# A change to a kernel

A Trainium2 kernel in raw Bass. Each change is traced through the code before it is run; then its result is given, and at the end why.

## The inputs

From the reference program:

~~~python
D_MODEL = 1024
BATCH = 1
SEQ = 512
DEPTH = 2
CHUNK = 64
REC_CHUNK = 16
Q_BLOCK = 128
N_MEM = 256
EPS = 1e-6
MASK_VALUE = -1e30
LB_FLOOR = 1e-30
MLA_HEADS = 4
MLA_Q_LORA = 256
MLA_KV_LORA = 256
MLA_NOPE = 128
MLA_ROPE = 64
MLA_V = 128
MLA_QK = MLA_NOPE + MLA_ROPE
ROPE_THETA = 10000.0
GLA_HEADS = 4
GLA_DK = 32
GLA_DV = 64
GLA_GATE_RANK = 16
GLA_TAU = 16.0
HGRN_HEADS = 4
HGRN_DK = 64
HGRN_DV = 64
D_MIX = MLA_HEADS * MLA_V + GLA_HEADS * GLA_DV + HGRN_HEADS * HGRN_DV
IN_SIZES = (
    MLA_Q_LORA, MLA_KV_LORA, MLA_ROPE,
    GLA_HEADS * GLA_DK, GLA_HEADS * GLA_DK, GLA_HEADS * GLA_DV,
    GLA_GATE_RANK, GLA_HEADS * GLA_DV,
    HGRN_HEADS * HGRN_DK, HGRN_HEADS * HGRN_DK,
    HGRN_HEADS * HGRN_DV, HGRN_HEADS * HGRN_DV,
)
P_IN = sum(IN_SIZES)
CA_HEADS = 4
CA_HEAD_DIM = 128
D_FF = 2816
CONV_WIDTH = 3
kernel_name = 'hybrid_mla_gla_hgrn2_memory_convglu'
~~~

The reference program's inputs, by name, type and shape:

~~~text
x: float32 [1, 512, 1024]
mem: float32 [1, 256, 1024]
positions: int32 [1, 512]
norm_mix: float32 [2, 1024]
w_in: float32 [2, 1024, 2384]
mla_q_lat_norm: float32 [2, 256]
w_q_up: float32 [2, 256, 768]
mla_kv_lat_norm: float32 [2, 256]
w_kv_up: float32 [2, 256, 1024]
mla_q_norm: float32 [2, 192]
mla_k_norm: float32 [2, 192]
gla_w_gate: float32 [2, 16, 128]
gla_b_gate: float32 [2, 128]
gla_out_norm: float32 [2, 64]
hgrn_lb_logits: float32 [2, 256]
hgrn_out_norm: float32 [2, 64]
w_mix_out: float32 [2, 1024, 1024]
norm_ca: float32 [2, 1024]
norm_mem: float32 [2, 1024]
w_ca_q: float32 [2, 1024, 512]
w_ca_kv: float32 [2, 1024, 1024]
ca_q_norm: float32 [2, 128]
ca_k_norm: float32 [2, 128]
w_ca_out: float32 [2, 512, 1024]
norm_ffn: float32 [2, 1024]
w_ffn_in: float32 [2, 1024, 5632]
ffn_conv_w: float32 [2, 3, 2816]
ffn_conv_b: float32 [2, 2816]
w_ffn_out: float32 [2, 2816, 1024]
~~~

## The kernel

This version passes the check below. Parts that the changes do not touch are left out, as marked.

~~~python
def build_trunk(nc, A, out):
    import concourse.bass as bass
    from concourse import mybir
    from contextlib import ExitStack
    import math
    import numpy as np
    f32, f32r, bf16 = mybir.dt.float32, mybir.dt.float32r, mybir.dt.bfloat16
    i32, u8 = mybir.dt.int32, mybir.dt.uint8
    ACT, ALU, AX = mybir.ActivationFunctionType, mybir.AluOpType, mybir.AxisListType
    P = 128
    DEPTH, D, P_IN = A["w_in"].shape
    SEQ = A["x"].shape[1]
    NM = A["mem"].shape[1]
    NT, KD, MT = SEQ // P, D // P, NM // P
    QL, KVL = A["w_q_up"].shape[1], A["w_kv_up"].shape[1]
    NH = 4
    NOPE = VD = P
    QK = A["w_q_up"].shape[2] // NH
    ROPE = QK - NOPE
# ... lines 20 to 30 left out
    C_BQ = C_ROPE + ROPE
# ... lines 32 to 40 left out
    ROPE_LR = ROPE + RANK
# ... lines 42 to 63 left out
    def rope_lr_parts(l, dst):
        d = dst[:, 0:KD * ROPE_LR].rearrange("p (k c) -> p k c", k=KD)
        for c0, c, n in ((0, C_ROPE, ROPE), (ROPE, C_LR, RANK)):
# ... lines 67 to 107 left out
    def half_of(name, w, nk_all, half, k0=0):
# ... lines 109 to 111 left out
    for half in range(2):
        half_of("mix", A["w_mix_out"], KD, half)
    def ckv_parts(half, n):
        def parts(l, dst):
            for k in range(2):
                r0 = (2 * n + k) * P
                src = A["w_ca_kv"][l, r0:r0 + P, :].rearrange("p (h two x) -> p h two x", two=2, x=P)[:, :, half, :]
# ... lines 119 to 127 left out
    for half in range(2):
# ... lines 129 to 133 left out
        for half in range(2):
# ... lines 135 to 137 left out
    with ExitStack() as ctx:
# ... lines 139 to 151 left out
        cos, sin = sb("cos", [P, NT, ROPE // 2]), sb("sin", [P, NT, ROPE // 2])
# ... lines 153 to 174 left out
        kr_rot, kr_tok = place("kr_rot", R6, [P, NT, ROPE]), place("kr_tok", R6 + 1, [P, NT, ROPE])
        rot_tab, r_diag = place("rot_tab", R6 + 8, [P, 8, NT, ROPE // 2]), place("r_diag", R6 + 12, [P, NT, P])
# ... lines 177 to 188 left out
        kT_r, kT_l = place("kT_r", R3, [P, NH, SEQ], f32r), place("kT_l", R3 + 8, [P, 2, SEQ], f32r)
# ... lines 190 to 233 left out
        ang = place("ang", R4 + 4, [P, NT, ROPE // 2])
        turns_i = place("turns_i", R4 + 5, [P, NT, ROPE // 2], i32)
        turns = place("turns", R4 + 6, [P, NT, ROPE // 2])
        over = place("over", R4 + 7, [P, NT, ROPE // 2])
        freq = place("freq", R4 + 8, [P, ROPE // 2])
        pairs = place("pairs", R4 + 9, [P, len(LEVELS), P // 2])
        pb = [ctx.enter_context(nc.psum_tensor(f"bank{i}", [P, 512], f32)) for i in range(8)]
        names = """lo_split hi_split slab_used spread_in mem_in rows_t gains_ready chain_v chain_a chain_p
            hT_mm h_in h_sq_done h_sq_sum r_cols_mm hk_mm hk_evac x_hi_done x_lo_done r_done r_diag_done r_mm r_bc_done
            lat_mm lat_evac lat_sq_done lat_sq_sum lat_hi_done lat_lo_done lat_ss_mm r_lat_done
            rope_mm rope_lr_done rope_t rope_evac q_mm q_evac k_mm k_evac v_mm v_evac qk_ss qk_r qk_done qkT_mm qkT_evac qkT_lo
# ... lines 245 to 251 left out
        S = {n: ctx.enter_context(nc.semaphore(n)) for n in names}
# ... lines 253 to 293 left out
        def odd_blocks(a, m):
            return a.rearrange("p f (b two m) -> p f b two m", two=2, m=m)[:, :, :, 1, :]
        PER_LAYER = dict(
            lo_split=NS, hi_split=NS, spread_in=16 * (1 + len(spread_of)), mem_in=16 * MT, zeroed=5, pair_prod=1, lat_sq_sum=2, tab_done=8,
            qk_prod=1, scores_base=2 * NT, decays_done=len(BLOCKS), k_level=2 * len(BLOCKS), h_sq_done=3 * KD, h_sq_sum=3, r_cols_mm=2, rope_mm=1, lat_mm=4,
            r_mm=2, feat_mm=len(FEATS), lat_ss_mm=1, rope_t=1, q_mm=2 * NT, k_mm=NT, v_mm=NT, tok_mm=2 * NT, qkT_mm=4 * NT,
# ... lines 300 to 302 left out
            k_evac=NT, v_evac=NT, qk_r=2 * NT, tok_evac=2 * NT, f_sig=1, q_silu=1, qkT_evac=4 * NT, gate_exp=1, gate_done=1,
# ... lines 304 to 306 left out
            lat_lo_done=4, feat_evac=len(FEATS), qkT_lo=2 * NT, qk_ss=2 * NT, qk_done=2 * NT, kr_done=1, q_scaled=1, gate_min=1, score_max=20,
# ... lines 308 to 310 left out
        def past(layer, name):
            return layer * PER_LAYER[name]
        with nc.Block() as block:
            arrivals, total = [], [0] * RAW
            @block.sync
            def _(sp):
# ... lines 317 to 331 left out
                for layer in range(DEPTH):
                    for i, (nk, cols, src) in enumerate(slabs):
                        gi = layer * NS + i
                        if i == slab_at["q_up", 0]:
                            sp.dma_start(w_gate[ROPE:ROPE_LR, :], A["gla_w_gate"][layer]).then_inc(S["spread_in"], 16)
# ... lines 337 to 355 left out
                for half in range(2):
                    for t in range(NT):
                        sp.wait_ge(S["h_added"], DEPTH * PER_LAYER["h_added"] - NT * (2 - half) + t + 1)
                        c = slice(half * HALF, (half + 1) * HALF)
                        sp.dma_start(out[0, t * P:(t + 1) * P, c], h_tok[:, t, c]).then_inc(stored, 16)
                sp.wait_ge(stored, 16 * 2 * NT)
            def block_decays(pool, layer):
                pool.wait_ge(S["qkT_mm"], past(layer, "qkT_mm") + 4 * NT)
                pool.wait_ge(S["gate_done"], past(layer, "gate_done") + 1)
                for li, m in enumerate(BLOCKS):
                    d = block_decay(m, slice(0, P), slice(0, 3)).rearrange("p f (b two) -> p f b two", two=2)
                    pool.tensor_tensor(block_decay(2 * m, slice(0, P), slice(0, 3)), d[:, :, :, 0], d[:, :, :, 1], ALU.mult
                                       ).then_inc(S["decays_done"], 1)
                    pool.wait_ge(S["decays_done"], past(layer, "decays_done") + li + 1)
            def pair_products(pool, layer):
                pool.wait_ge(S["q_level"], past(layer, "q_level") + 2)
                pool.wait_ge(S["diag_mm"], past(layer, "diag_mm") + 1)
                pairs_of_ = [a[:, :, :].rearrange("p f (b two) -> p f b two", two=2) for a in (qk, Q, K, decay)]
# ... lines 374 to 376 left out
                for f in (slice(0, 1), slice(1, 3)):
                    pool.tensor_tensor(even[2][:, f], even[2][:, f], odd[3][:, f], ALU.mult).then_inc(S["k_level"], 1)
            def score_base(pool, x):
                v = small[:, DIAG:DIAG + 16 * NT].rearrange("p (two n e) -> p n e two", two=2, n=NT)
                for n in range(NT):
                    pool.tensor_tensor((scores_g, scores_h)[x][:, n].rearrange("p h (c two) -> p h c two", two=2),
                                       pair_eye[:, :].rearrange("p (c two) -> p c two", two=2).unsqueeze(1).to_broadcast([P, NH, P // 2, 2]),
# ... lines 384 to 392 left out
            def recurrences(pool, layer):
# ... lines 394 to 398 left out
                for li, m in enumerate(LEVELS):
                    for x, f in enumerate((slice(0, 1), slice(1, 3))):
                        pool.wait_ge(S["sweep_mm"], past(layer, "sweep_mm") + 4 * li + 2 * (x + 1))
                        d = block_decay(m, slice(0, P), f).rearrange("p f (b two) -> p f b two", two=2)[:, :, :, 1:2]
                        k = K[:, f, :].rearrange("p f (b two m) -> p f b two m", two=2, m=m)[:, :, :, 0, :]
# ... lines 404 to 412 left out
            def _(pool):
# ... lines 414 to 418 left out
                eyes = [a[:, :].rearrange("p (c two) -> p c two", two=2) for a in (pair_eye, ident)]
# ... lines 420 to 438 left out
                for layer in range(DEPTH):
                    for i, (nk, cols, _) in enumerate(slabs):
# ... lines 441 to 446 left out
                        if i == slab_at["kv_up", 1]:
                            pool.wait_ge(S["spread_in"], past(layer, "spread_in") + 16 * (1 + len(spread_of)))
                            pool.wait_ge(S["tables_done"], 2)
                            for z, name in enumerate(("mla_q_norm", "mla_k_norm")):
                                g1, g2 = (spread_col(name)[:, x:x + ROPE // 2].unsqueeze(1).to_broadcast([P, NT, ROPE // 2])
                                          for x in (NOPE, NOPE + ROPE // 2))
# ... lines 453 to 460 left out
                        if i == slab_at["cig", 0]:
                            pool.wait_ge(S["qkT_mm"], past(layer, "qkT_mm") + 4 * NT)
# ... lines 463 to 474 left out
            def _(pe):
# ... lines 476 to 484 left out
                for layer in range(DEPTH):
# ... lines 486 to 577 left out
                    def token_group(names, b0, cols, x, k0, ready, done, evac, nt=NT, before={}, x2=None, k2=None, opened=False, turned=False):
                        nk_all = sum(slabs[slab_at[n]][0] for n in names)
                        k = 0
                        for i, n in enumerate(names):
# ... lines 582 to 584 left out
                            for kk in range(slabs[slab_at[n]][0]):
# ... lines 586 to 588 left out
                                for t in range(nt):
                                    if k == 0 and not opened:
                                        claim(b0 + t)
                                    c = slice(t * P, (t + 1) * P)
# ... lines 593 to 671 left out
                    for t in range(NT):
                        mm = pe.transpose(pb[6][:, t * ROPE:(t + 1) * ROPE], rope_lr[0:ROPE, t * P:(t + 1) * P], ident[0:ROPE, 0:ROPE])
# ... lines 674 to 681 left out
                    for n in range(1, len(FEATS)):
                        feature_chunk(("feat", n), n % 4, 0, S["feat_mm"], (S["feat_evac"], past(layer, "feat_evac") + n + 1))
                        if n == 2:
                            claim(7)
                            pe.wait_ge(S["spread_in"], past(layer, "spread_in") + 16 * (1 + len(spread_of)))
                            mark(pe.matmul(pb[7][:, :], w_gate[ROPE:ROPE_LR, :], rope_lr[ROPE:ROPE_LR, :], start=True, stop=True), S["gate_mm"])
                            freed[7] = (S["gate_min"], past(layer, "gate_min") + 1)
                    def transpose_qk(z, ts):
                        src = (q_tok, k_tok)[z]
                        for t in ts:
                            pe.wait_ge(S["qk_done"], past(layer, "qk_done") + z * NT + t + 1)
                            b = 2 * (t % 2)
                            claim(b)
                            for hd in range(NH):
                                mm = pe.transpose(pb[b][:, hd * P:(hd + 1) * P], src[:, t, PAIR * (hd // 2) + P * (hd % 2):][:, 0:P], ident[:, :])
                            mark(mm, S["qkT_mm"])
                            freed[b] = (S["qkT_evac"], past(layer, "qkT_evac") + 2 * (z * NT + t) + 1)
                            claim(b + 1)
                            for r in range(2):
                                mm = pe.transpose(pb[b + 1][:, r * P:(r + 1) * P], src[:, t, PAIR * r + 2 * NOPE:PAIR * (r + 1)], ident[:, :])
                            mark(mm, S["qkT_mm"])
                            freed[b + 1] = (S["qkT_lo"], past(layer, "qkT_lo") + z * NT + t + 1)
                    def tok_unit(name, group, k, ts, after=lambda p: None):
                        wh, wl = use((name, k // 2))
                        for t in ts:
                            if k == 0:
                                claim(4 + t)
                            mm = product(pb[4 + t][:, 0:TOK_COLS], (x_hi[:, k, t * P:(t + 1) * P], x_lo[:, k, t * P:(t + 1) * P]),
                                         (wh[:, k % 2, :], wl[:, k % 2, :]), k == 0, k == KD - 1, lambda p: after(3 * (t - ts[0]) + p))
                            if k == KD - 1:
                                last = mark(mm, S["tok_mm"])
                                freed[4 + t] = (S["tok_evac"], past(layer, "tok_evac") + group * NT + t + 1)
                        if k % 2 and ts[-1] == NT - 1:
                            released[layer * NS + slab_at[name, k // 2]] = \
                                last if k == KD - 1 else mark(mm, S["cig_half" if (name, k) == ("cig", 3) else "slab_used"])
                    for k in range(KD):
                        tok_unit("bvr", 0, k, range(NT))
                        if k in (1, 3):
                            transpose_qk(0, (k - 1, k))
                        if k in (5, 6):
                            transpose_qk(1, (2 * k - 10, 2 * k - 9))
                    def diagonals(pair, p):
                        if p == 0:
                            claim(3)
                            if pair:
                                pe.wait_ge(S["pair_prod"], past(layer, "pair_prod") + 1)
                            else:
                                pe.wait_ge(S["qk_prod"], past(layer, "qk_prod") + 1)
                        for j in (2 * p, 2 * p + 1):
                            n, f = j // 3, j % 3
                            c, hs = (8 * n, slice(0, NH)) if f == 0 else (8 * n + NH + 2 * (f - 1), slice(NH, NH + 2))
                            mm = pe.matmul(pb[3][:, c:c + hs.stop - hs.start], qk[:, f, n * P:(n + 1) * P], head_of[:, hs],
                                           start=True, stop=True)
                        if p == 5:
                            mark(mm, S["diag_mm"])
                            freed[3] = (S["diag_evac"], past(layer, "diag_evac") + pair + 1)
                    def dense_between(i):
                        first = sum(CIG_UNITS.get(j, 0) for j in range(i))
                        for u in range(first, first + CIG_UNITS.get(i, 0)):
                            ts = (2 * (u % 2), 2 * (u % 2) + 1)
                            if i in (3, 7):
# ... lines 743 to 752 stand in the diff
                        return pe.matmul(o, qT_r[rows_, hd, t * P:(t + 1) * P], kT_l[rows_, hd // 2, 0:n], start=False, stop=True)
                    attend(0, MLA_BANKS, MLA_GROUPS, mla_score, lambda t: (t + 1) * P, lambda n: n * P,
                           lambda n, hd: v_tok[:, n, hd * VD:(hd + 1) * VD], [probsT], probs, between=dense_between)
                    mixed = [0]
                    def mix_units(where):
                        for u in range(mixed[0], mixed[0] + MIX_UNITS[where]):
                            k, c = u // NT, u % NT
                            wh, wl = use(("mix", 0, k // 2))
                            if k == 0:
                                claim(4 + c)
                            if c == 0:
                                pe.wait_ge(S["pv_lo"], past(layer, "pv_lo") + k + 1)
                            mm = product(pb[4 + c][:, :], (wh[:, k % 2, c * P:(c + 1) * P], wl[:, k % 2, c * P:(c + 1) * P]),
                                         (ya_hi[:, k, :], ya_lo[:, k, :]), k == 0, False)
                            if k % 2 and c == NT - 1:
                                released[layer * NS + slab_at["mix", 0, k // 2]] = mark(mm, S["slab_used"])
                        mixed[0] += MIX_UNITS[where]
                    for li, m in enumerate(LEVELS):
                        for x in range(2):
                            pe.wait_ge(S["qx_done"], past(layer, "qx_done") + 2 * li + x + 1)
                            pe.wait_ge(S["k_level"], past(layer, "k_level") + 2 * li + x + 1)
                            for n in range(NT):
                                b = 2 * x + n // 2
                                if n % 2 == 0:
                                    claim(b)
                                bank = pb[b][:, (n % 2) * 256:(n % 2 + 1) * 256].rearrange("p (h c m) -> p h c m", h=NH, m=m)
                                q = Qx[x][li % 2][:, :, n * P:(n + 1) * P].rearrange("p h (c two m) -> p h c two m", two=2, m=m)
                                parts = [(2 * m * c, m, slice(c, c + 1)) for c in range(P // (2 * m))] if m >= 32 else \
                                    [(0, P, slice(0, P // (2 * m)))]
                                for j, nj, cs in parts:
                                    for f in range(1 + x):
                                        hs = slice(0, NH) if x == 0 else slice(2 * f, 2 * f + 2)
                                        mm = pe.matmul(bank[j:j + nj, hs, cs, :], K[:, x + f, n * P + j:n * P + j + nj],
                                                       q[:, hs, cs, 1, :], start=True, stop=True)
                                if n % 2:
                                    mark(mm, S["sweep_mm"])
                                    freed[b] = (S["swept"], past(layer, "swept") + 4 * li + b + 1)
                        mix_units("sweep")
                    pe.wait_ge(S["k_level"], past(layer, "k_level") + 2 * len(BLOCKS))
                    for f in range(3):
                        claim(f)
                        for n in range(NT):
                            mm = pe.transpose(pb[f][:, n * P:(n + 1) * P], K[:, f, n * P:(n + 1) * P], ident[:, :])
                        mark(mm, S["khat_t"])
                        freed[f] = (S["khat_evac"], past(layer, "khat_evac") + f + 1)
                    mix_units("k_hat")
                    pe.wait_ge(S["tok_evac"], past(layer, "tok_evac") + 2 * NT)
                    for n in range(NT - 1):
                        b = U_BANKS[n]
                        claim(b)
                        pe.wait_ge(S["khat_evac"], past(layer, "khat_evac") + 3)
                        pe.matmul(pb[b][:, 0:256], k_hat[:, 0, n, :], bv_tok[:, n, 0:256], start=True, stop=True)
                        for f in range(2):
                            mm = pe.matmul(pb[b][:, 256 + f * P:256 + (f + 1) * P], k_hat[:, 1 + f, n, :],
                                           ci_tok[:, n, f * P:(f + 1) * P], start=True, stop=True)
                        mark(mm, S["u_mm"])
                        freed[b] = (S["state_done"], past(layer, "state_done") + n + 1)
                    for n in range(NT):
# ... lines 811 to 816 left out
                        if n:
                            pe.wait_ge(S["state_done"], past(layer, "state_done") + n)
                            for f in range(3):
                                c = slice(0, 256) if f == 0 else slice(P + f * P, 2 * P + f * P)
# ... lines 821 to 917 left out
            def _(act_):
# ... lines 919 to 928 left out
                def gains_in(r0, r1, n):
                    act_.wait_ge(S["rows_t"], n)
                    act_.activation(gains_all[:, :, r0:r1], pb[6][:, 0:DEPTH * P].rearrange("p (l r) -> p l r", l=DEPTH)[:, :, 0:r1 - r0],
                                    ACT.Copy).then_inc(S["gains_ready"], 1)
# ... lines 933 to 935 left out
                for layer in range(DEPTH):
                    def split_through(i):
                        while nsplit[0] <= min(i, DEPTH * NS - 1):
# ... lines 939 to 943 left out
                            act_.activation(w_hi[k % SPLIT][:, 0:n], raw[k % RAW][:, 0:n], ACT.Copy).then_inc(S["hi_split"], 1)
# ... lines 945 to 951 left out
                    def norm(w, name, ks):
                        for k in ks:
                            act_.wait_ge(S["h_added"], past(layer, "h_added") + (w - 1 if w < 3 else 3) * H_ADDS + k + 1)
                            act_.activation(x_hi[:, k, :], h[:, k, :], ACT.Copy,
# ... lines 956 to 964 left out
                    def attend(base, banks, groups, n_keys, scale, pT, pr, y, turns_first, between):
# ... lines 966 to 980 left out
                        def turned(j):
# ... lines 982 to 985 left out
                            for t in groups[j % n_groups]:
                                nb = n_keys(t) // P
                                ev = act_.activation(pT[hd % len(pT)][:, 0:nb, t * P:(t + 1) * P],
                                                     pb[turn_banks[j % len(turn_banks)]][:, c:c + nb * P].rearrange("p (n q) -> p n q", n=nb), ACT.Copy)
                                c += nb * P
                            ev.then_inc(S["probsT_evac"], 1)
                        for i in range(items + pv_after(base)):
# ... lines 993 to 999 left out
                            if 0 <= j < items and j % n_groups == n_groups - 1:
                                hd = j // n_groups
                                act_.wait_ge(S["pv_mm"], past(layer, "pv_mm") + base // MLA_ITEMS * NH + hd + 1)
                                act_.activation(y[:, hd, :], pb[pv_banks[hd % len(pv_banks)]][:, :], ACT.Copy).then_inc(S["pv_hi"], 1)
                            between(i)
                    def expand(li, x, hd):
                        f, r0, dk = (0, GDK * hd, GDK) if x == 0 else (1 + hd // 2, HDK * (hd % 2), HDK)
                        r = slice(r0, r0 + dk)
                        dst, src = (odd_blocks(a, LEVELS[li]) for a in (Qx[x][li % 2][r, hd:hd + 1, :], Q[r, f:f + 1, :]))
                        ex = act_.activation(dst, src, ACT.Copy)
                        if hd == NH - 1:
                            ex.then_inc(S["qx_done"], 1)
                    if layer == 0:
                        split_through(0)
                        for k in range(KD):
                            act_.wait_ge(S["hT_mm"], k + 1)
                            act_.activation(x_hi[:, k, :], pb[k][:, :], ACT.Copy, scale=gain_of(0, "norm_mix", k)).then_inc(S["x_hi_done"], 1)
                        split_through(1)
                        for k in range(1, KD):
                            act_.wait_ge(S["x_lo_done"], k + 1)
                            act_.activation(h[:, k, :], pb[k][:, :], ACT.Copy).then_inc(S["h_in"], 1)
# ... lines 1021 to 1027 left out
                        act_.activation(h[:, 0, :], pb[7][:, :], ACT.Copy).then_inc(S["h_in"], 1)
# ... lines 1029 to 1039 left out
                    for n in range(4):
# ... lines 1041 to 1044 left out
                        act_.activation(lat_hi[:, n, :], lat[:, n, :], ACT.Copy, scale=g_).then_inc(S["lat_hi_done"], 1)
                    ahead(("feat", 0))
                    act_.wait_ge(S["lat_ss_mm"], past(layer, "lat_ss_mm") + 1)
                    inverse_rms(small[:, R_LAT + 8:R_LAT + 16], small[:, R_LAT:R_LAT + 8], pb[1][:, 0:8], QL, S["r_lat_done"])
                    act_.wait_ge(S["rope_t"], past(layer, "rope_t") + 1)
                    act_.activation(kr_tok[:, :, :], pb[6][:, 0:NT * ROPE].rearrange("p (t c) -> p t c", t=NT), ACT.Copy
                                    ).then_inc(S["rope_evac"], 1)
                    act_.wait_ge(S["r_lat_done"], past(layer, "r_lat_done") + 1)
                    for n in range(2):
                        ahead(("q_up", n))
                        for t in range(NT):
                            act_.wait_ge(S["q_mm"], past(layer, "q_mm") + NT * n + t + 1)
                            act_.activation(q_tok[:, t, n * 2 * QK:(n + 1) * 2 * QK], pb[4 * n + t][:, 0:2 * QK], ACT.Copy,
                                            scale=small[:, R_LAT + 8 + t:R_LAT + 9 + t]).then_inc(S["q_evac"], 1)
                    act_.wait_ge(S["lat_ss_mm"], past(layer, "lat_ss_mm") + 1)
                    for t in range(NT):
                        act_.wait_ge(S["q_evac"], past(layer, "q_evac") + NT + t + 1)
                        act_.activation(q_sq[:, t, :], q_tok[:, t, :], ACT.Square).then_inc(S["sq_done"], 1)
                    ahead(("kv_up", 0))
                    for t in range(NT):
                        act_.wait_ge(S["k_mm"], past(layer, "k_mm") + t + 1)
                        act_.activation(nope_of(k_tok, t), pb[t][:, :].rearrange("p (r h x) -> p r h x", r=2, h=2), ACT.Copy,
                                        scale=small[:, R_LAT + 12 + t:R_LAT + 13 + t]).then_inc(S["k_evac"], 1)
                    ahead(("kv_up", 1))
                    for t in range(NT):
                        act_.wait_ge(S["v_mm"], past(layer, "v_mm") + t + 1)
                        act_.activation(v_tok[:, t, :], pb[4 + t][:, :], ACT.Copy,
                                        scale=small[:, R_LAT + 12 + t:R_LAT + 13 + t]).then_inc(S["v_evac"], 1)
                    for t in range(NT):
                        act_.wait_ge(S["k_evac"], past(layer, "k_evac") + t + 1)
                        act_.activation(k_sq[:, t, :].rearrange("p (r h x) -> p r h x", r=2, h=2), nope_of(k_tok, t), ACT.Square
                                        ).then_inc(S["sq_done"], 1)
                    def r_mix(t):
                        return small[:, R_MIX + 8 + t:R_MIX + 9 + t]
                    ahead(("feat", 1))
                    for t in range(NT):
                        c = R_QK + 4 * t
                        act_.wait_ge(S["qk_ss"], past(layer, "qk_ss") + t + 1)
                        link(act_.activation(small[:, c + 96:c + 100], small[:, c + 64:c + 68], ACT.Ln, bias=eps_c[:, 2:3]))
                        act_.activation(small[:, c + 128:c + 132], small[:, c + 96:c + 100], ACT.Exp, scale=-0.5).then_inc(S["qk_r"], 1)
                    for t in range(NT):
                        ahead(("feat", t + 2))
                        if t == 2:
                            act_.wait_ge(S["gate_mm"], past(layer, "gate_mm") + 1)
                            link(act_.activation(gate_tmp[:, :], pb[7][:, :], ACT.Abs, bias=gain_of(layer, "gla_b_gate", 0)))
                            link(act_.activation(gate_tmp[:, :], gate_tmp[:, :], ACT.Exp, scale=-1.0))
                            act_.activation(gate_tmp[:, :], gate_tmp[:, :], ACT.Ln, bias=ones[:, 0:1]).then_inc(S["gate_exp"], 1)
                        c = R_QK + 4 * (NT + t)
                        act_.wait_ge(S["qk_ss"], past(layer, "qk_ss") + NT + t + 1)
                        inverse_rms(small[:, c + 128:c + 132], small[:, c + 96:c + 100], small[:, c + 64:c + 68], QK, S["qk_r"])
                    ahead(("bvr", 0))
                    act_.wait_ge(S["gate_min"], past(layer, "gate_min") + 1)
                    act_.activation(decay[:, 0, :], decay[:, 0, :], ACT.Exp, scale=1.0 / TAU).then_inc(S["gate_done"], 1)
                    def qkT(z, ts):
                        dn, dr = ((qT_n, qT_r), (kT_n, kT_r))[z]
                        halves = slice(0, ROPE), slice(ROPE, 2 * ROPE)
                        for t in ts:
                            b = 2 * (t % 2)
                            act_.wait_ge(S["qkT_mm"], past(layer, "qkT_mm") + 2 * (z * NT + t) + 1)
                            act_.activation(dn[:, :, t * P:(t + 1) * P], pb[b][:, :].rearrange("p (h q) -> p h q", h=NH),
                                            ACT.Copy, scale=gain_of(layer, "mla_qk_nope", 0) if z else 1.0).then_inc(S["qkT_evac"], 1)
# ... lines 1106 to 1113 stand in the diff
                    ahead(("bvr", 1))
                    act_.wait_ge(S["feat_evac"], past(layer, "feat_evac") + 2)
                    link(act_.activation(K[:, 1:3, :], decay[:, 1:3, :], ACT.Sigmoid, scale=-1.0))
                    act_.activation(decay[:, 1:3, :], decay[:, 1:3, :], ACT.Sigmoid).then_inc(S["f_sig"], 1)
                    act_.wait_ge(S["feat_evac"], past(layer, "feat_evac") + 4)
                    act_.activation(Q[:, 1:3, :], Q[:, 1:3, :], ACT.Silu).then_inc(S["q_silu"], 1)
                    qkT(0, (2, 3))
                    ahead(("bvr", 2))
                    act_.wait_ge(S["nope_done"], 1)
                    qkT(1, (0, 1))
                    ahead(("bvr", 3))
                    qkT(1, (2, 3))
                    for t in range(NT):
                        act_.wait_ge(S["tok_mm"], past(layer, "tok_mm") + t + 1)
                        act_.activation(bv_tok[:, t, :], pb[4 + t][:, 0:256], ACT.Copy, scale=r_mix(t))
                        act_.activation(sg_tok[:, t, 0:256], pb[4 + t][:, 256:512], ACT.Silu, scale=r_mix(t)).then_inc(S["tok_evac"], 1)
                    act_.preload_act_table_set(LOG_EXP)
                    ahead(("cig", 0))
                    def attention_between(i):
                        if i in (3, 7):
                            pair = i == 7
                            act_.wait_ge(S["diag_mm"], past(layer, "diag_mm") + pair + 1)
                            c = DIAG + 8 * NT * pair
                            act_.activation(small[:, c:c + 8 * NT], pb[3][:, 0:8 * NT], ACT.Copy).then_inc(S["diag_evac"], 1)
                        if i == 2:
                            ahead(("cig", 1))
                        if i == 7:
                            ahead(("cig", 2))
                        if i == 11:
                            ahead(("cig", 3))
                        if i == EXPANDS:
                            act_.wait_ge(S["zeroed"], past(layer, "zeroed") + 2)
                            act_.wait_ge(S["q_level"], past(layer, "q_level") + 4)
                        if EXPANDS <= i < EXPANDS + NH:
                            for e in (2 * (i - EXPANDS), 2 * (i - EXPANDS) + 1):
                                expand(0, e // NH, e % NH)
                    attend(0, MLA_BANKS, MLA_GROUPS, lambda t: (t + 1) * P,
                           lambda hd, t: small[:, R_QK + 128 + 4 * t + hd:R_QK + 129 + 4 * t + hd],
                           [probsT], probs, ya_hi, True, attention_between)
                    for t in range(NT):
                        act_.wait_ge(S["tok_mm"], past(layer, "tok_mm") + NT + t + 1)
                        act_.activation(ci_tok[:, t, :], pb[4 + t][:, 0:256], ACT.Copy, scale=r_mix(t))
                        act_.activation(sg_tok[:, t, 256:512], pb[4 + t][:, 256:512], ACT.Copy, scale=r_mix(t)).then_inc(S["tok_evac"], 1)
                    for li, m in enumerate(LEVELS):
                        for x in range(2):
                            if li + 1 < len(LEVELS):
                                act_.wait_ge(S["q_level"], past(layer, "q_level") + 4 + 2 * li + x + 1)
                                if li == 0:
                                    act_.wait_ge(S["zeroed"], past(layer, "zeroed") + 4 + x)
                                else:
                                    act_.wait_ge(S["sweep_mm"], past(layer, "sweep_mm") + 4 * (li - 1) + 2 * (x + 1))
                                for hd in range(NH):
                                    expand(li + 1, x, hd)
                        if li == 1:
                            ahead(("mix", 0, 0))
                    act_.wait_ge(S["tok_evac"], past(layer, "tok_evac") + 2 * NT)
                    act_.activation(sg_tok[:, :, 256:512], sg_tok[:, :, 256:512], ACT.Silu).then_inc(S["sg_done"], 1)
                    act_.preload_act_table_set(LOG_EXP)
                    for f in range(3):
                        act_.wait_ge(S["khat_t"], past(layer, "khat_t") + f + 1)
                        act_.activation(k_hat[:, f], pb[f][:, :].rearrange("p (n q) -> p n q", n=NT), ACT.Copy).then_inc(S["khat_evac"], 1)
# ... lines 1175 to 1185 left out
                    for c in range(4):
                        act_.wait_ge(S["yT_mm"], past(layer, "yT_mm") + c + 1)
                        act_.activation(yb_hi[:, c, :], pb[c][:, :], ACT.Copy).then_inc(S["yT_hi"], 1)
# ... lines 1189 to 1196 left out
                    for k in range(KD):
                        act_.wait_ge(S["memT_mm"], past(layer, "memT_mm") + k // 2 + 1)
                        act_.activation(m_hi[:, k, :], pb[4 + k // 2][:, (k % 2) * NM:(k % 2 + 1) * NM], ACT.Copy,
# ... lines 1200 to 1203 left out
                    def memory_half(half):
                        for m in range(MT):
                            act_.wait_ge(S["ckv_mm"], past(layer, "ckv_mm") + MT * half + m + 1)
                            act_.activation(ckv_tok[:, m, half * HALF:(half + 1) * HALF], pb[4 - 4 * half + m][:, :], ACT.Copy,
# ... lines 1208 to 1216 left out
                    for t in range(NT):
                        act_.wait_ge(S["cq_mm"], past(layer, "cq_mm") + t + 1)
                        act_.activation(cq_tok[:, t, :], pb[t][:, :], ACT.Copy,
                                        scale=small[:, R_CA + 8 + t:R_CA + 9 + t]).then_inc(S["cq_evac"], 1)
                    ahead(("ckv", 1, 0))
                    for r in range(2):
                        act_.wait_ge(S["ckT_mm"], past(layer, "ckT_mm") + r + 1)
                        act_.activation(ckT[:, 2 * r:2 * r + 2, :], pb[2 + r][:, :].rearrange("p (h q) -> p h q", h=2), ACT.Copy,
                                        scale=gain_of(layer, "ca_k_norm", 0)).then_inc(S["ckT_evac"], 1)
                    ahead(("ckv", 1, 1))
                    for t in range(NT):
                        act_.wait_ge(S["cqT_mm"], past(layer, "cqT_mm") + t + 1)
                        act_.activation(cqT[:, :, t * P:(t + 1) * P], pb[4 + t][:, :].rearrange("p (h q) -> p h q", h=NH),
                                        ACT.Copy, scale=gain_of(layer, "ca_q_norm", 0)).then_inc(S["cqT_evac"], 1)
# ... lines 1231 to 1247 left out
                    for g in range(FG):
                        for c in range(FCG):
# ... lines 1250 to 1256 left out
                            if layer == DEPTH - 1 and n in (2, 4):
                                for i in range(2 * (n - 2), 2 * n):
                                    act_.wait_ge(S["hk_mm"], i + 1)
                                    act_.activation(h_tok[:, i // 2, i % 2 * HALF:(i % 2 + 1) * HALF], pb[4 + i % 4][:, :], ACT.Copy
# ... lines 1261 to 1264 left out
                            act_.activation(a_hi[:, c, :], act[n % 2][:, :], ACT.Copy).then_inc(S["a_hi_done"], 1)
# ... lines 1266 to 1275 left out
            def _(dve):
                link = chain(dve, S["chain_v"])
                link(dve.memset(ones[:, :], 1.0))
                inv = (np.float32(THETA) ** (-np.arange(0, ROPE, 2, dtype=np.float32) / np.float32(ROPE))).astype(np.float32)
                for j in range(ROPE // 2 - 1):
                    dve.memset(freq[:, j:j + 1], float(inv[j]))
                link(dve.memset(freq[:, ROPE // 2 - 1:ROPE // 2], float(inv[-1])))
# ... lines 1283 to 1297 left out
                def angles_reduced():
                    dve.wait_ge(S["pos_in"], 16)
                    link(dve.tensor_copy(pos_f[:, :], pos_i[:, :]))
                    link(dve.tensor_tensor(ang[:, :, :], pos_f[:, :].unsqueeze(2).to_broadcast([P, NT, ROPE // 2]),
                                           freq[:, :].unsqueeze(1).to_broadcast([P, NT, ROPE // 2]), ALU.mult))
# ... lines 1303 to 1320 left out
                for layer in range(DEPTH):
# ... lines 1322 to 1391 left out
                    def add_to_tokens(base):
                        dve.wait_ge(S["hk_evac"], 2 * NT)
                        for half in range(2):
                            for t in range(NT):
                                dve.wait_ge(S["proj_mm"], past(layer, "proj_mm") + base + half * NT + t + 1)
                                c = slice(half * HALF, (half + 1) * HALF)
# ... lines 1398 to 1439 left out
                    R2_ = ROPE // 2
# ... lines 1441 to 1449 left out
                    def query(t):
                        c = R_QK + 4 * t
                        dve.wait_ge(S["sq_done"], past(layer, "sq_done") + t + 1)
                        dve.tensor_reduce(four(c), nope_of(q_sq, t), AX.X, ALU.add)
                        link(dve.tensor_reduce(four(c + 32), rope_of(q_sq, t), AX.X, ALU.add))
                        dve.tensor_tensor(small[:, c + 64:c + 68], small[:, c:c + 4], small[:, c + 32:c + 36], ALU.add
                                          ).then_inc(S["qk_ss"], 1)
                        rope = rope_of(q_tok, t)
                        halves = rope[:, :, :, 0:R2_], rope[:, :, :, R2_:ROPE]
                        dve.wait_ge(S["tab_done"], past(layer, "tab_done") + 4)
                        rot = r_diag[:, :, :].rearrange("p a (r h x) -> p a r h x", r=2, h=2)
                        rotate(*halves, [rot_tab[:, j, t, :].unsqueeze(1).unsqueeze(1).to_broadcast([P, 2, 2, R2_]) for j in range(4)],
                               [rot[:, j] for j in range(4)], halves).then_inc(S["qk_done"], 1)
                        dve.wait_ge(S["qk_done"], past(layer, "qk_done") + t + 1)
                    def shared_rope_key():
                        dve.wait_ge(S["rope_evac"], past(layer, "rope_evac") + 1)
                        dve.wait_ge(S["tab_done"], past(layer, "tab_done") + 8)
                        halves = kr_tok[:, :, 0:R2_], kr_tok[:, :, R2_:ROPE]
                        link(rotate(*halves, [rot_tab[:, 4 + j] for j in range(4)], [r_diag[:, j, :].rearrange("p (t x) -> p t x", t=NT) for j in range(4)],
                                    (kr_rot[:, :, 0:R2_], kr_rot[:, :, R2_:ROPE])))
                        sq = r_diag[:, 0:2, :].rearrange("p a c -> p (a c)").rearrange("p (t x) -> p t x", t=NT)
                        link(dve.tensor_tensor(sq, kr_tok[:, :, :], kr_tok[:, :, :], ALU.mult))
                        dve.tensor_reduce(small[:, R_KR:R_KR + NT], sq, AX.X, ALU.add).then_inc(S["kr_done"], 1)
                        dve.wait_ge(S["kr_done"], past(layer, "kr_done") + 1)
                    def key_squares(t):
                        c = R_QK + 4 * (NT + t)
                        dve.wait_ge(S["sq_done"], past(layer, "sq_done") + NT + t + 1)
                        link(dve.tensor_reduce(small[:, c:c + 4], k_sq[:, t, :].rearrange("p (h x) -> p h x", h=NH), AX.X, ALU.add))
                        dve.tensor_scalar(small[:, c + 64:c + 68], small[:, c:c + 4], small[:, R_KR + t:R_KR + t + 1], None, ALU.add
                                          ).then_inc(S["qk_ss"], 1)
                    def key(t):
                        nope, rope = nope_of(k_tok, t), rope_of(k_tok, t)
                        dve.wait_ge(S["qk_r"], past(layer, "qk_r") + NT + t + 1)
                        factor = four(R_QK + 4 * (NT + t) + 128).unsqueeze(3)
                        dve.tensor_tensor(nope, nope, factor.to_broadcast([P, 2, 2, NOPE]), ALU.mult)
                        dve.tensor_tensor(rope, kr_rot[:, t, :].unsqueeze(1).unsqueeze(1).to_broadcast([P, 2, 2, ROPE]),
                                          factor.to_broadcast([P, 2, 2, ROPE]), ALU.mult).then_inc(S["qk_done"], 1)
                    dests = [decay[:, 1, :], decay[:, 2, :], Q[:, 1, :], Q[:, 2, :], Q[:, 0, :], K[:, 0, :]]
                    def feature(n):
                        dve.wait_ge(S["feat_mm"], past(layer, "feat_mm") + n + 1)
                        dve.scalar_tensor_tensor(dests[n], pb[n % 4][:, :], GDK ** -0.5 if n == 4 else 1.0, r_bc[:, :],
                                                 ALU.mult, ALU.mult).then_inc(S["feat_evac"], 1)
                    feature(0)
                    if layer == 0:
                        dve.wait_ge(S["pairs_made"], len(LEVELS))
                        link(dve.tensor_copy(pair_mask[:, :, :], pairs[:, :, :]))
                    for t in range(NT):
                        query(t)
                    shared_rope_key()
                    for t in range(NT):
                        feature(t + 1)
                        key_squares(t)
                        if t:
                            key(t - 1)
                    dve.wait_ge(S["gate_exp"], past(layer, "gate_exp") + 1)
                    link(dve.tensor_scalar(decay[:, 0, :], pb[7][:, :], gain_of(layer, "gla_b_gate", 0), 0.0, ALU.add, ALU.min))
                    dve.tensor_tensor(decay[:, 0, :], decay[:, 0, :], gate_tmp[:, :], ALU.subtract).then_inc(S["gate_min"], 1)
                    key(NT - 1)
                    feature(len(FEATS) - 1)
# ... lines 1509 to 1517 stand in the diff
                            ev.then_inc(S["qkT_lo"], 1)
                    qkT_low(0, (0, 1))
                    dve.wait_ge(S["f_sig"], past(layer, "f_sig") + 1)
                    for n in range(2):
                        r, fl = lb_rest[:, n:n + 1], lb_floor[:, n:n + 1]
                        dve.tensor_scalar(K[:, 1 + n, :], K[:, 1 + n, :], r, None, ALU.mult)
                        link(dve.tensor_scalar(decay[:, 1 + n, :], decay[:, 1 + n, :], r, fl, ALU.mult, ALU.add))
                        dve.tensor_scalar(decay[:, 1 + n, :], decay[:, 1 + n, :], 1.0, None, ALU.min)
                    dve.wait_ge(S["feat_evac"], past(layer, "feat_evac") + 6)
                    dve.wait_ge(S["q_silu"], past(layer, "q_silu") + 1)
                    dve.tensor_scalar(Q[:, 1:3, :], Q[:, 1:3, :], HDK ** -0.5, None, ALU.mult).then_inc(S["q_scaled"], 1)
                    qkT_low(0, (2, 3))
                    qkT_low(1, range(NT))
                    def next_queries(x, m):
                        f = slice(1, 3) if x else slice(0, 1)
                        if m == 0:
                            ins = dve.tensor_tensor(Q[:, f, :], Q[:, f, :], decay[:, f, :], ALU.mult)
                        else:
                            q = odd_blocks(Q[:, f, :], m)
                            d = block_decay(m, slice(0, P), f).rearrange("p f (b two) -> p f b two", two=2)[:, :, :, 0:1]
                            ins = dve.tensor_tensor(q, q, d.to_broadcast([P, 1 + x, SEQ // (2 * m), m]), ALU.mult)
                        ins.then_inc(S["q_level"], 1)
                    def first_queries(i):
                        if i == 3:
                            dve.wait_ge(S["qk_prod"], past(layer, "qk_prod") + 1)
                            dve.wait_ge(S["gate_done"], past(layer, "gate_done") + 1)
                        if i in (3, 4):
                            next_queries(i - 3, 0)
                        if i == 7:
                            dve.wait_ge(S["pair_prod"], past(layer, "pair_prod") + 1)
                        if i in (7, 8):
                            next_queries(i - 7, 1)
                    attend(0, MLA_BANKS, MLA_GROUPS, lambda t: (t + 1) * P, R_QK + 128, True, probs, ya_hi, ya_lo, first_queries)
                    for li, m in enumerate(LEVELS):
                        dve.wait_ge(S["decays_done"], past(layer, "decays_done") + li + 2)
                        for x in range(2):
                            dve.wait_ge(S["qx_done"], past(layer, "qx_done") + 2 * li + x + 1)
                            next_queries(x, m)
                        mask = pair_mask[:, li, :].rearrange("p (c m) -> p c m", m=m).unsqueeze(1).to_broadcast([P, 2 * NH, P // (2 * m), m])
                        for x, sc in enumerate((scores_g, scores_h)):
                            if li == 0:
                                dve.wait_ge(S["scores_base"], past(layer, "scores_base") + NT * (x + 1))
                            for two in range(2):
                                dve.wait_ge(S["sweep_mm"], past(layer, "sweep_mm") + 4 * li + 2 * x + two + 1)
                                bank = pb[2 * x + two][:, :].rearrange("p (f c m) -> p f c m", f=2 * NH, m=m)
                                pair = sc[:, 2 * two:2 * two + 2].rearrange("p n h q -> p (n h) q")
                                dve.copy_predicated(odd_blocks(pair, m), mask, bank).then_inc(S["swept"], 1)
                    dve.wait_ge(S["zeroed"], past(layer, "zeroed") + 3)
                    for n in range(NT - 1):
                        dve.wait_ge(S["u_mm"], past(layer, "u_mm") + n + 1)
                        for hh in range(2 * NH):
                            f, r0, dk = (0, GDK * hh, GDK) if hh < NH else (1 + (hh - NH) // 2, HDK * (hh % 2), HDK)
                            r, c = slice(r0, r0 + dk), slice(64 * hh, 64 * hh + 64)
                            u = pb[U_BANKS[n]][r, c]
                            if n == 0:
                                st = dve.tensor_copy(state[r, n, c], u)
                            else:
# ... lines 1575 to 1679 left out
~~~

## The check

Each version is built for the chip and then run in the instruction-level simulator with its race detector on. The run must end, and the outputs must be finite and agree with the reference within bounds. A version can fail by a data race, a semaphore race, a deadlock, NaN or inf, wrong values, a read of memory that it has not written, or a refusal by the build. The simulator fills memory that was never written with NaN and refuses most reads of bytes that still belong to an earlier tile.

## Change 1, to the kernel above

~~~diff
--- before.py
+++ after.py
@@ -743,10 +743,11 @@
                                 tok_unit("cig", 1, u // 2, ts, lambda p: diagonals(i == 7, p))
                             else:
                                 tok_unit("cig", 1, u // 2, ts)
-                    pe.wait_ge(S["qkT_evac"], past(layer, "qkT_evac") + 4 * NT)
-                    pe.wait_ge(S["qkT_lo"], past(layer, "qkT_lo") + 2 * NT)
                     pe.wait_ge(S["v_evac"], past(layer, "v_evac") + NT)
                     def mla_score(o, hd, t, n):
+                        if hd == 0:
+                            pe.wait_ge(S["qkT_evac"], past(layer, "qkT_evac") + 2 * (NT + t) + 2)
+                            pe.wait_ge(S["qkT_lo"], past(layer, "qkT_lo") + NT + t + 1)
                         pe.matmul(o, qT_n[:, hd, t * P:(t + 1) * P], kT_n[:, hd, 0:n], start=True, stop=False)
                         pe.matmul(o, qT_r[:, hd, t * P:(t + 1) * P], kT_r[:, hd, 0:n], start=False, stop=False)
                         rows_ = slice(ROPE * (hd % 2), ROPE * (hd % 2 + 1))
@@ -1106,8 +1107,6 @@
                             act_.wait_ge(S["qkT_mm"], past(layer, "qkT_mm") + 2 * (z * NT + t) + 2)
                             two = pb[b + 1][:, 0:2 * P].rearrange("p (r q) -> p r q", r=2)
                             for r in range(2):
-                                if z:
-                                    act_.activation(dr[halves[1 - r], r::2, t * P:(t + 1) * P], two[halves[r]], ACT.Copy)
                                 ev = act_.activation(dr[halves[r], r::2, t * P:(t + 1) * P], two[halves[r]], ACT.Copy)
                             ev.then_inc(S["qkT_evac"], 1)
                     qkT(0, (0, 1))
@@ -1509,9 +1508,13 @@
                     def qkT_low(z, ts):
                         for t in ts:
                             two = pb[2 * (t % 2) + 1][:, 0:2 * P].rearrange("p (r q) -> p r q", r=2)
+                            halves = slice(0, ROPE), slice(ROPE, 2 * ROPE)
                             dve.wait_ge(S["qkT_evac"], past(layer, "qkT_evac") + 2 * (z * NT + t) + 2)
+                            if z:
+                                for r in range(2):
+                                    dve.tensor_copy(kT_r[halves[1 - r], r::2, t * P:(t + 1) * P], two[halves[r]])
                             for r in range(2):
-                                half, other = slice(ROPE * r, ROPE * (r + 1)), slice(ROPE * (1 - r), ROPE * (2 - r))
+                                half, other = halves[r], halves[1 - r]
                                 hi = (qT_r, kT_r)[z][half, r::2, t * P:(t + 1) * P].bitcast(f32)
                                 lo = kT_l[half, :, t * P:(t + 1) * P] if z else qT_r[other, r::2, t * P:(t + 1) * P]
                                 ev = dve.tensor_tensor(lo, two[half], hi, ALU.subtract)
~~~

### Trace

1. The hunks in order.
- PE: the two waits in front of MLA attention (`qkT_evac` at `+ 4 * NT`, `qkT_lo` at `+ 2 * NT`) go. `mla_score` gains waits for `hd == 0`: `qkT_evac` at `2 * (NT + t) + 2` and `qkT_lo` at `NT + t + 1`. The `v_evac` wait stays.
- ScalarE, `qkT`: for z=1 the copy into `dr[halves[1 - r], r::2, ...]`, which is the duplicate half of `kT_r`, goes. The last copy still increments `qkT_evac`.
- VectorE, `qkT_low`: `halves` is named, and for z=1 two `tensor_copy` write that duplicate half from bank `2 * (t % 2) + 1`. `half, other` become the same slices by another name.

2. Counts on `qkT_evac`. ScalarE gives 2 increments per (z, t), in the order `qkT(0,(0,1))`, `qkT(0,(2,3))`, `qkT(1,(0,1))`, `qkT(1,(2,3))`. With NT=4, z=0 ends at 8. Key block t ends at 2*(4+t)+2: 10, 12, 14, 16 for t = 0..3. The last equals the old 4*NT = 16. Deleting the duplicate copies removes no increment, since those copies carried none. `PER_LAYER` has `qkT_evac=4 * NT`, so layer 1 starts at 16 and waits for 26 up to 32.

3. Counts on `qkT_lo`. VectorE increments once per (z, t): z=0 gives 1..4, and `qkT_low(1, range(NT))` gives 5..8. The wait `NT + t + 1` is 5, 6, 7, 8. Each is reached only after the copies and subtractions of that block. The constant `qkT_lo=2 * NT` is 8, which agrees. Each semaphore has one incrementing engine here, so no other increment can stand in for the expected one.

4. Does each score find all its operands ready? For t=0, n=128: query block 0 and key block 0. A `qkT_evac` of 10 implies all 8 query increments, and a `qkT_lo` of 5 implies all four query low parts. For t=2, n=384: keys 0..2, waits 14 and 7. For t=3, n=512: waits 16 and 8. The keys read are 0 to t, never beyond. `kT_n`, both halves of `kT_r` and `kT_l` of those blocks are covered by the two waits together.

5. Heads 1 to 3 have no wait. Can one precede the head-0 wait for its t? The PE body of `attend` is left out, but the ScalarE side of the same items prints `hd = j // n_groups` and `groups[j % n_groups]`. All groups of head 0 therefore come before head 1. A wait on the PE queue holds what follows it, and waits at t=0..3 on head 0 raise the level seen to 16 and 8 whatever the group order. A lower wait after a higher one passes at once.

6. The removed waits may have guarded banks too. `transpose_qk` leaves `freed[b]` for banks 0 and 2 on `qkT_evac` at `2*(z*NT+t)+1`, and for banks 1 and 3 on `qkT_lo` at `z*NT+t+1`. For z=1, t=3 that is bank 2 on 15 and bank 3 on 8; for t=2, bank 0 on 13 and bank 1 on 7. ScalarE alone reads the nope banks. The new VectorE copies read only bank 1 or 3, ahead of the subtraction that increments `qkT_lo`. A claim of any of the four thus waits for its last reader. `diagonals` shows `claim(3)`. The claim lines inside `attend` are among those left out; nothing printed shows a score written without one.

7. PSUM collision between ScalarE and VectorE on the rope bank. The Trainium skill ("PSUM — Partial Sum Buffer") says that two engines in the same bank and quadrant at once raise an error, reads included. VectorE waits for `2 * (z * NT + t) + 2` before its first copy, and that increment sits on ScalarE's last read of this bank. For z=1, t=0 that is 10. ScalarE's next read of bank 1 is t=2, behind a transpose that claims bank 1 and needs `qkT_lo` 5. The new copies lie inside this interval.

8. Are the duplicates the right bytes? For r=0 the old copy wrote `kT_r[64:128, 0::2]` from `two[0:64]`; the new one does the same. For r=1: `kT_r[0:64, 1::2]` from `two[64:128]`, again identical. Middle block t=2 uses bank 1, columns 256:384; t=3 uses bank 3, columns 384:512. The shapes are 64 x 2 x 128 on both sides.

9. Hazard on VectorE between a new copy and the subtraction after it? The skill ("VectorE: DVE Perf Modes") says that program order alone does not protect a same-engine read after write. The subtraction for r=0 reads `kT_r[0:64, 0::2]`, while the copies wrote `[64:128, 0::2]` and `[0:64, 1::2]`. For r=1 it reads `[64:128, 1::2]`. Partitions or heads differ in every pair, so no byte is read after being written here. The bytes it does read came from ScalarE, covered by the same `qkT_evac` wait. The output `kT_l` is another tensor.

10. Completion of the new writes before the PE read: the increment is on the second subtraction, later in VectorE's queue than both copies. The Trainium skill ("PSUM — Partial Sum Buffer") calls this queue strict FIFO, and the first subtraction already relied on that increment in the same manner.

11. Reuse of region R3 by `kT_r`. Could VectorE now write over a tile still in use? It writes block t only after ScalarE has written the other half of the same block, and ScalarE does so after `nope_done` and its earlier waits. ScalarE formerly wrote these very bytes after the same waits, so the chain is inherited. The previous layer's scores read both halves and precede this layer's transposes on PE.

12. Legality. `tensor_copy` reads fp32 PSUM and writes SBUF. It has one tensor input, so the rule on two PSUM inputs does not arise. The output starts at partition 64 or 0 and the input at 0 or 64; the z=0 subtraction makes the same shift from `two[half]` to `qT_r[other]`, also with float32r output. The copy casts to float32r as that subtraction does. Even a different rounding of the duplicate would only multiply the query's low part.

13. Deadlock? All transposes are issued in the `bvr` loop, before attention. ScalarE's `qkT` and VectorE's `qkT_low` need only those, and every new wait is at or below a level that the old code demanded earlier. PE may now start scores early, but ScalarE and VectorE reach their attention code only after finishing their own transposition work, so `probs` is not written sooner relative to it.

14. Forecast: the riskiest new access is the VectorE write of the duplicate half of `kT_r`, read by the second score matmul. It is closed by `pe.wait_ge(S["qkT_lo"], past(layer, "qkT_lo") + NT + t + 1)`. What remains is the unseen claim order inside PE's `attend`. A pass is expected.

Verdict before the run: it passes the check (chance of passing: 88 in 100).

### Result

The version passed the check. It also gave the right result on a Trainium2 chip.

## Why change 1 passed

A near version failed with a data race:

~~~text
PsumBankConflict: PSUM bank conflict (core 0): Activation READ(bank1) and the earlier DVE READ(bank1) both use PSUM bank 1, partitions 0-31, and nothing orders them: the earlier instruction is DVE instruction #168 and engine Activation is only synchronized with DVE instructions through #165.
Prior Instruction I-12061 : DVE TensorCopy wait:S[qkT_mm]>=10 out=[dt.float32r@kT_r_72_set+131072:[[2048, 64], [1024, 2], [1, 128]]] in=[dt.float32@bank1_set:[[512, 64], [1, 256]]] 
Current Instruction I-9928 : ACT Activation wait:S[qkT_mm]>=10 out=[dt.float32r@kT_r_72_set:[[2048, 64], [1024, 2], [1, 128]]] in=[dt.float32@bank1_set:[[512, 64], [1, 256]], 0, 1, 0] func=ActivationFunctionType.Copy 
~~~

From that version to this one:

~~~diff
--- before.py
+++ after.py
@@ -744,8 +744,9 @@
                             else:
                                 tok_unit("cig", 1, u // 2, ts)
-                    pe.wait_ge(S["qkT_evac"], past(layer, "qkT_evac") + 4 * NT)
-                    pe.wait_ge(S["qkT_lo"], past(layer, "qkT_lo") + 2 * NT)
                     pe.wait_ge(S["v_evac"], past(layer, "v_evac") + NT)
                     def mla_score(o, hd, t, n):
+                        if hd == 0:
+                            pe.wait_ge(S["qkT_evac"], past(layer, "qkT_evac") + 2 * (NT + t) + 2)
+                            pe.wait_ge(S["qkT_lo"], past(layer, "qkT_lo") + NT + t + 1)
                         pe.matmul(o, qT_n[:, hd, t * P:(t + 1) * P], kT_n[:, hd, 0:n], start=True, stop=False)
                         pe.matmul(o, qT_r[:, hd, t * P:(t + 1) * P], kT_r[:, hd, 0:n], start=False, stop=False)
@@ -1509,9 +1510,8 @@
                             two = pb[2 * (t % 2) + 1][:, 0:2 * P].rearrange("p (r q) -> p r q", r=2)
                             halves = slice(0, ROPE), slice(ROPE, 2 * ROPE)
+                            dve.wait_ge(S["qkT_evac"], past(layer, "qkT_evac") + 2 * (z * NT + t) + 2)
                             if z:
-                                dve.wait_ge(S["qkT_mm"], past(layer, "qkT_mm") + 2 * (z * NT + t) + 2)
                                 for r in range(2):
                                     dve.tensor_copy(kT_r[halves[1 - r], r::2, t * P:(t + 1) * P], two[halves[r]])
-                            dve.wait_ge(S["qkT_evac"], past(layer, "qkT_evac") + 2 * (z * NT + t) + 2)
                             for r in range(2):
                                 half, other = halves[r], halves[1 - r]
~~~

The easiest place to break is the rope bank, which ScalarE and VectorE both read. For key block 0 it is bank 1. ScalarE waits for `qkT_mm` at 2*(4+0)+2 = 10, makes two copies, and increments `qkT_evac` to 10 on the last. In `qkT_low`, `dve.wait_ge(S["qkT_evac"], past(layer, "qkT_evac") + 2 * (z * NT + t) + 2)` stands before the new `tensor_copy` pair, so VectorE reads bank 1 only after ScalarE has finished.

The near version put that wait after the copies and gave them `qkT_mm` instead. Its message names DVE TensorCopy I-12061 and ACT Activation I-9928. Both have `wait:S[qkT_mm]>=10`, both read bank 1 and nothing orders them. The two destinations in `kT_r` are different halves, so the fault is the bank. The rule comes from the message and from the skill page on PSUM, which counts two engines' reads of one bank and quadrant as a collision.

On the other side, `freed[b + 1]` on `qkT_lo` keeps the next transpose out until VectorE has finished. The moved PE waits also hold: on head 0 they need `qkT_evac` 10, 12, 14, 16 and `qkT_lo` 5, 6, 7, 8, and the last pair equals the old 4 * NT and 2 * NT.

The trace in hindsight. The forecast was right. Step 7 decided it: it put VectorE's first copy behind `qkT_evac` 10, on ScalarE's last read of the bank, which is the order the near version lacked. Steps 2 to 4 recount correctly, as do the freed values 15, 8, 13 and 7 in step 6. No step's conclusion proves false here. One clause of step 13 is too narrow: it says that `qkT` and `qkT_low` need only the transposes, while `qkT_low` also waits for ScalarE's `qkT_evac`, and the calls stand behind `nope_done`, `feat_evac`, `f_sig` and `q_silu`. The change touches none of those waits, so its verdict on deadlock stands. Steps 5 and 6 lean on PE's `attend`, whose body is left out. The passing run and the right chip result are consistent with step 6's claims there, and with step 12 on the copy into float32r at shifted partitions.

To carry over. When a copy out of PSUM moves from ScalarE to VectorE, check that its reads are ordered against the other engine's reads of that bank and quadrant, one way or the other, not merely behind the matmul or transpose that filled it, even if both only read.
